# A change to a kernel

A Trainium2 kernel in raw Bass. Each change is traced through the code before it is run; then its result is given, and at the end why.

## The inputs

From the reference program:

~~~python
D_MODEL = 1024
BATCH = 1
SEQ = 512
DEPTH = 1
GRID_W = 64
CTX_LEN = 256
RET_HEADS = 4
RET_DK = D_MODEL // RET_HEADS
RET_DV = 2 * D_MODEL // RET_HEADS
RET_CHUNK = 128
DIFF_DH = 64
DIFF_HEADS = D_MODEL // (2 * DIFF_DH)
DIFF_DV = 2 * DIFF_DH
Q_BLOCK = 128
N_EXPERTS = 32
TOP_K = 4
D_FF = D_MODEL
SWIGLU_LIMIT = 7.0
SWIGLU_ALPHA = 1.702
MOE_BLOCK = 128
ROPE_BASE = 10000.0
EPS = 1e-6
RET_QK_W = RET_HEADS * RET_DK
RET_V_W = RET_HEADS * RET_DV
DIFF_QK_W = DIFF_HEADS * 2 * DIFF_DH
DIFF_V_W = DIFF_HEADS * DIFF_DV
IN_SPLITS = (RET_QK_W, RET_QK_W, RET_V_W, RET_V_W, DIFF_QK_W, DIFF_QK_W, DIFF_V_W, D_MODEL, D_MODEL)
IN_COLS = sum(IN_SPLITS)
kernel_name = "hybrid_retention_diffattn_moe_dit_block"
_drawn_inputs = setup_inputs
def setup_inputs(seed: int = 0) -> dict:
    key = jax.random.key(seed)
    ks = jax.random.split(key, 32)
    f32 = jnp.float32
    nrm = lambda k, shape, s: jax.random.normal(k, shape, f32) * s
    decay_base = jnp.asarray(np.log(2.0 ** (5 + np.arange(RET_HEADS)) - 1.0), f32)
    return {
        "x": nrm(ks[0], (BATCH, SEQ, D_MODEL), 1.0),
        "c": nrm(ks[1], (BATCH, D_MODEL), 1.0),
        "ctx": nrm(ks[2], (BATCH, CTX_LEN, D_MODEL), 1.0),
        "c_ctx": nrm(ks[3], (D_MODEL,), 1.0),
        "norm1_g": 1.0 + nrm(ks[4], (DEPTH, D_MODEL), 0.1),
        "norm2_g": 1.0 + nrm(ks[5], (DEPTH, D_MODEL), 0.1),
        "w_mod": nrm(ks[6], (DEPTH, D_MODEL, 6 * D_MODEL), 0.5 * D_MODEL ** -0.5),
        "b_mod": nrm(ks[7], (DEPTH, 6 * D_MODEL), 0.02),
        "w_in": nrm(ks[8], (DEPTH, D_MODEL, IN_COLS), D_MODEL ** -0.5),
        "ret_decay_logit": decay_base[None, None, :] + nrm(ks[9], (DEPTH, 2, RET_HEADS), 0.1),
        "ret_norm_g": 1.0 + nrm(ks[10], (DEPTH, RET_HEADS, RET_DV), 0.1),
        "diff_q_norm_g": 1.0 + nrm(ks[11], (DEPTH, DIFF_DH), 0.1),
        "diff_k_norm_g": 1.0 + nrm(ks[12], (DEPTH, DIFF_DH), 0.1),
        "diff_lambda": nrm(ks[13], (DEPTH, 4, DIFF_DH), 0.1),
        "diff_norm_g": 1.0 + nrm(ks[14], (DEPTH, DIFF_DV), 0.1),
        "w_br_ret": nrm(ks[15], (DEPTH, RET_V_W, D_MODEL), RET_V_W ** -0.5),
        "w_br_diff": nrm(ks[16], (DEPTH, DIFF_V_W, D_MODEL), DIFF_V_W ** -0.5),
        "w_out": nrm(ks[17], (DEPTH, D_MODEL, D_MODEL), D_MODEL ** -0.5),
        "router_w": nrm(ks[18], (DEPTH, D_MODEL, N_EXPERTS), D_MODEL ** -0.5),
        "router_b": nrm(ks[19], (DEPTH, N_EXPERTS), 0.01),
        "exp_w1": nrm(ks[20], (DEPTH, N_EXPERTS, D_MODEL, 2 * D_FF), D_MODEL ** -0.5),
        "exp_b1": nrm(ks[21], (DEPTH, N_EXPERTS, 2 * D_FF), 0.02),
        "exp_w2": nrm(ks[22], (DEPTH, N_EXPERTS, D_FF, D_MODEL), D_FF ** -0.5),
        "exp_b2": nrm(ks[23], (DEPTH, N_EXPERTS, D_MODEL), 0.02),
    }
def setup_inputs(seed=0):
    import zlib
    import numpy as np
    out = dict(_drawn_inputs(seed))
    spreads = {}
    factors = {'ret_norm_g': 3.147,
     'diff_q_norm_g': 5.822,
     'diff_k_norm_g': 6.012,
     'diff_lambda': 8.0,
     'diff_norm_g': 2.776,
     'router_b': 4.099,
     'exp_b1': 8.0,
     'exp_b2': 8.0}
    for name, (base, spread) in spreads.items():
        noise = np.random.default_rng([zlib.crc32(name.encode()), seed]).standard_normal(out[name].shape)
        drawn = base * np.exp(spread * noise) if base else spread * noise
        out[name] = __import__('jax').numpy.asarray(drawn.astype(out[name].dtype))
    for name, factor in factors.items():
        out[name] = (out[name] * factor).astype(out[name].dtype)
    return out
~~~

## The kernel

This version passes the check below. Parts that the changes do not touch are left out, as marked.

~~~python
import math
from contextlib import ExitStack
import concourse.bass as bass
from concourse import mybir
F32 = mybir.dt.float32
F32R = mybir.dt.float32r
BF16 = mybir.dt.bfloat16
I32 = mybir.dt.int32
U32 = mybir.dt.uint32
ALU = mybir.AluOpType
ACT = mybir.ActivationFunctionType
AX = mybir.AxisListType
P = 128
# ... lines 14 to 16 left out
LT = L // P
# ... lines 18 to 20 left out
TT = T // P
COL = 512
KH = 4
NRAW = 2
# ... lines 25 to 32 stand in the diff
GRID_W = 64
GRID_H = L // GRID_W
DH = 64
HG = 4
GROUPS = 2
N_EXPERTS = 32
TOP_K = 4
# ... lines 40 to 44 left out
H = P // 2
SLOTS_H = L // H
FULL, REST = divmod(L * TOP_K, (SLOTS_H - 1) * H + 1)
OVER = FULL * (SLOTS_H - 2) + max(0, (REST - 1) // H - 1)
MAX_BLOCKS = N_EXPERTS + OVER
# ... lines 50 to 75 left out
MOE0, MOE_N = OUT0 + 4, 12
FIRST = 8
FIRST_DOWN, LAST_DOWN = (0, 1, 2), (3,)
C_ID = 0
C_TRI = C_ID + P
C_WIN = C_TRI + P
WIN = 2 * L - P
C_ROPE_R = C_WIN + WIN
# ... lines 84 to 90 left out
N_CONST = C_EYE3 + N_EXPERTS
# ... lines 92 to 100 left out
A_XN = 4096
A_GFB, A_GAB, A_A2B, A_SH2B = 8192, 9216, 10240, 11264
A_H2T = 0
A_HT = 12288
A_BSRC = 2048
A_GAP = 13312
# ... lines 107 to 113 stand in the diff
QK_BANKS = (1, 2, 3, 4)
def extra_k_bank(h):
    return 1 if h else 0
# ... lines 117 to 139 left out
def chunk(i, j):
    return j if isinstance(i, int) and i == 0 else i * MOE_N - (MOE_N - FIRST) + j
def rounds(i, j):
    first = (j if isinstance(i, int) and i == 0 else j - (MOE_N - FIRST)) % ERAW
    before = (first < MOD_SLOTS) + (first + MOD_SLOTS < MOD_N) + (first in OUT_RAW[::3])
    if isinstance(i, int) and i == 0:
# ... lines 146 to 149 left out
def raw_slot(i, j):
    return j % ERAW if isinstance(i, int) and i == 0 else (j - (MOE_N - FIRST)) % ERAW
# ... lines 152 to 171 left out
def build(nc, a, scratch):
    mod_d, h2_d, list_d, acc_d, accr_d = scratch
    ctx = ExitStack()
    with ctx:
# ... lines 176 to 179 left out
        cst = sb("cst", [P, N_CONST])
        raw_at = (nc.sbuf_base + 31) // 32 * 32
        raw = sb("raw", [P, RSLOTS, KH, COL])
        piece_parts = nc.alloc_sbuf_tensor_at("piece_parts", [P, 2, D], F32R, offset=raw_at + 4 * 2 * KH * COL)
        whi = sb("whi", [P, NSPL, KH, COL], F32R)
        wlo = sb("wlo", [P, NSPL, KH, COL], F32R)
# ... lines 186 to 189 left out
        ar_at = (nc.sbuf_base + 31) // 32 * 32
        ar = sb("ar", [P, A_WORDS])
        v_high = nc.alloc_sbuf_tensor_at("v_high", [P, TT, DV], F32R, offset=ar_at + 4 * A_V)
        v_low = nc.alloc_sbuf_tensor_at("v_low", [P, TT, DV], F32R, offset=ar_at + 4 * A_RAWQK)
# ... lines 194 to 199 stand in the diff
        ones = sb("ones", [P, 16])
        ss = sb("ss", [P, 16])
        sm = sb("sm", [P, 16])
        rs = sb("rs", [P, 16])
        rs2 = sb("rs2", [P, 8])
        half = sb("half", [P, 16])
# ... lines 206 to 211 left out
        nmx = sb("nmx", [P, 2, 2])
# ... lines 213 to 216 left out
        def F(off, *shape):
            n = 1
            for s in shape:
                n *= s
            v = ar[:, off:off + n]
            if len(shape) == 1:
                return v
            names = "abc"[:len(shape)]
            return v.rearrange("p (%s) -> p %s" % (" ".join(names), " ".join(names)),
                               **{names[k]: shape[k] for k in range(len(shape) - 1)})
        ps = ctx.enter_context(nc.psum_tensor("ps", [P, 8, 512], F32))
        psf = ps[:, :, :].rearrange("p b n -> p (b n)")
        ident = cst[:, C_ID:C_ID + P]
# ... lines 230 to 244 left out
        e_hi = sem("e_hi")
        e_lo = sem("e_lo")
        e_used = sem("e_used")
# ... lines 248 to 323 left out
        n2_done = sem("n2_done")
# ... lines 325 to 338 left out
        listed = sem("listed")
# ... lines 340 to 343 left out
        gathered = sem("gathered")
# ... lines 345 to 349 left out
        cur_ready = sem("cur_ready")
# ... lines 351 to 356 left out
        glu_done = sem("glu_done")
# ... lines 358 to 374 left out
        bias_lo = sem("bias_lo")
        stored = sem("stored")
        gate_buf = [F(A_TMP, 2, COL)[:, c % 2, :] for c in range(KC)] + [F(A_OY + c % 7 * COL, COL) for c in range(KC)]
        hh = [h[:, :, :].rearrange("p a b -> p (a b)").rearrange("p (s k n) -> p s k n", s=3, k=KH) for h in (hhi, hlo)]
        bias = [hh[0][:, 2, q, :] for q in range(2)]
        sel, sel2, fold = (hh[0][:, 2, 2, k * P:(k + 1) * P] for k in range(3))
        bias2 = hh[0][:, 2, 3, :]
        low_bank = [hh[1][H:P, 2, k, :] for k in range(KH)]
        low_banks = hh[1][H:P, 2, :, :]
        out_w = [[w[:, 0:KC, L:T], v[:, 0], v[:, 1], w[:, 0:KH, 0:L]] for w, v in ((hhi, whi), (hlo, wlo))]
# ... lines 385 to 387 left out
        mod_hl = [(yhi[:, :, :], ylo[:, :, :]), (whi[:, 1], wlo[:, 1]), mod_h, (yhi[:, :, :], ylo[:, :, :])]
        crow = F(A_XT, P)[0:2 * KC, :]
        piece = raw[:, 2, :, :].rearrange("p k n -> p (k n)").rearrange("p (a n) -> p a n", a=2)
        piece_acc, piece_b = (raw[:, 3, 2 * k:2 * k + 2, :].rearrange("p k n -> p (k n)") for k in range(2))
# ... lines 392 to 399 stand in the diff
        count_i = sb("count_i", [1, 2], I32)
        cur = sb("cur", [P, 2], I32)
        cur_of = [sb(f"cur{k}", [P, 2], I32) for k in range(2)]
        nxt = sb("nxt", [P, 2], I32)
        half_rows = sb("half_rows", [P, 2], I32)
        soon = sb("soon", [P, 2], I32)
        lamt = F(A_GAP, 4, DH)
        linit = F(A_GAP + 4 * DH, N_EXPERTS, 2).bitcast(I32)
        lgt = F(A_GAP + 4 * DH + 2 * N_EXPERTS, 4, 8)
        lgx = F(A_GAP + 4 * DH + 2 * N_EXPERTS + 32, 8)
        rt = [A_RT]
# ... lines 411 to 422 left out
        gate = R(LT, TOP_K)
        gsum = R(LT, 2)
        logit = R(LT, N_EXPERTS)
        onehot = R(LT * TOP_K, N_EXPERTS)
        mask3 = R(LT, N_EXPERTS)
        slot = R(LT * TOP_K)
        junk32 = R(N_EXPERTS)
        lrow = R(LT * TOP_K).bitcast(I32)
        lval = R(LT * TOP_K, 2).bitcast(I32)
# ... lines 432 to 435 left out
        slots_i = F(A_SLOTS + P, P).bitcast(I32)
        earlier = F(A_SLOTS + 2 * P, LT, N_EXPERTS)
        place1 = F(A_SLOTS + 3 * P, LT, 2)
        first = F(A_SLOTS + 3 * P + 2 * LT, 2, 2)
# ... lines 440 to 446 stand in the diff
        b2 = F(A_GAB, COL)
        q_high, k_high = yhi[:, 2:4, :], ylo[:, 2:4, :]
        ret_q, ret_k = F(A_QT, 2, L), F(A_KT, 2, T)
# ... lines 450 to 456 left out
        def _(sp):
            def load(src, base, per, i, j, cols=COL):
                m = base - RET0 + j - NRAW + 1
                if isinstance(i, int) and per * i + base - RET0 + j < NRAW:
# ... lines 461 to 466 left out
                if cols != COL:
                    dst = dst.rearrange("p k (s n) -> p (k s) n", n=cols)
# ... lines 469 to 474 left out
            sp.dma_start(cst[:, C_ID:C_ID + P], a["consts"][:, C_ID:C_ID + P]).then_inc(s_cvec, 16)
# ... lines 476 to 565 left out
            for t in range(LT):
                sp.dma_start(F(A_XN, LT, D)[:, t, :], a["x"][t * P:(t + 1) * P, :]).then_inc(s_x[t // 2], 16)
# ... lines 568 to 571 left out
            for r in range(4):
                sp.dma_start(F(A_BSRC, D)[32 * r:32 * r + 32, :], a["exp_b1"][:, r // 2 * D:(r // 2 + 1) * D]).then_inc(b_loaded, 16)
            def one(e):
                return slice(e, e + 1) if isinstance(e, int) else bass.ds(e, 1)
            def load_w1(e, i, j):
# ... lines 577 to 581 left out
                sp.dma_start(e_raw[raw_slot(i, j)], a["exp_w1"][one(e), j * P:(j + 1) * P, :].rearrange(
                    "o p n -> p (o n)")).then_inc(e_loaded[raw_slot(i, j)], 16)
            def load_w2(e, i, j, k):
                sp.wait_ge(e_lo, chunk(i, j) - ERAW + 1)
                sp.dma_start(e_raw[raw_slot(i, j)].rearrange("p (a n) -> p a n", a=2),
                             a["exp_w2"][one(e), k * 2 * P:(k + 1) * 2 * P, :].rearrange(
                                 "o (a p) n -> p (o a) n", p=P)).then_inc(e_loaded[raw_slot(i, j)], 16)
            for j in range(RSLOTS - 1):
                load_w1(0, 0, j)
            for t in range(LT):
                sp.wait_ge(xn_done, 2 * t + 2)
                sp.dma_start(a["out"][t * P:(t + 1) * P, :], F(A_XN, LT, D)[:, t, :]).then_inc(stored, 16)
# ... lines 594 to 600 left out
                sp.wait_ge(n2_done, t + 1)
# ... lines 602 to 622 left out
            end = sp.value_load(count_i[0:1, 1:2], min_val=N_EXPERTS - 1, max_val=MAX_BLOCKS - 1)
# ... lines 624 to 629 left out
            sp.wait_ge(stored, 16 * LT)
        @block.gpsimd
        def _(pool):
# ... lines 633 to 668 left out
            for k in range(3):
                if k == 2:
                    pool.wait_ge(hi_made, 1)
                    pool.dma_start(cst[:, P:N_CONST], a["consts"][:, P:N_CONST]).then_inc(s_const, 16)
# ... lines 673 to 712 left out
            def list_tile(t, k0=0, k1=TOP_K):
                pool.wait_ge(route_ready, t + 1)
                for n in range(t * TOP_K + k0, t * TOP_K + k1):
                    pool.indirect_dma_start(list_d, bass.IndirectOffsetOnAxis(ap=lrow[:, n:n + 1], axis=0),
                                            lval[:, n, :], None).then_inc(listed, 16)
            def gather(rows, half=False):
                pool.indirect_dma_start(F(A_XG, D)[0:H] if half else F(A_XG, D), None, h2_d,
                                        bass.IndirectOffsetOnAxis(ap=rows, axis=0),
                                        bounds_check=L - 1, oob_is_err=False).then_inc(gathered, 16)
# ... lines 722 to 733 left out
            pool.tensor_copy(cur_of[0][:, :], firsti[:, 0, :]).then_inc(cur_ready, 1)
            pool.wait_ge(xt_turned, 2)
            pool.wait_ge(gathered, 16)
            gather(firsti[:, 1, 0:1])
            pool.wait_ge(listed, 16 * LT * TOP_K)
# ... lines 739 to 753 left out
            def next_gather(i, place2, made, half):
                pool.wait_ge(xt_turned, i * 2 + 4)
                pool.wait_ge(gathered, i * 16 + 32)
# ... lines 757 to 762 left out
            def rows_of(i, place, half, buf):
# ... lines 764 to 767 left out
                if buf is None:
                    if not isinstance(i, int) or i > FIRST_LATE:
                        pool.tensor_copy(cur[0:H, :], soon[0:H, :]).then_inc(cur_ready, 1)
                        pool.wait_ge(cur_ready, i)
# ... lines 772 to 775 left out
                else:
                    pool.tensor_copy(cur_of[buf][0:m, :], entries(place, half)).then_inc(cur_ready, 1)
# ... lines 778 to 796 left out
            pool.wait_ge(stored, 16 * LT)
# ... lines 798 to 806 left out
            end = pool.value_load(count_i[0:1, 1:2], min_val=N_EXPERTS - 1, max_val=MAX_BLOCKS - 1)
            halves = a["out"].rearrange("t (c n) -> (t c) n", c=2)
            def last_rows():
                pool.wait_ge(pool_m, end * 2 + 1)
# ... lines 811 to 815 left out
                pool.wait_ge(pool_m, end * 2 + 3)
                pool.wait_ge(gathered, n_items * 16 + 32)
                hold()
                for c in range(2):
                    pool.wait_ge(half_out, c + 1)
                    if c == 0:
                        pool.wait_ge(y_added, end * 16)
# ... lines 823 to 828 left out
        def _(act):
            def hi(base, per, i, j):
# ... lines 831 to 834 left out
                act.activation(whi[:, j % NSPL, :, :], raw[:, s, :, :], ACT.Copy).then_inc(hi_made, 1)
# ... lines 836 to 845 left out
            def x_keep(t):
                for q in range(2):
                    act.wait_ge(x_turned, 2 * t + q + 1 + (2 if t >= LT else 0))
                    act.activation(F(A_XT, KC, T)[:, 4 * q:4 * q + 4, t * P:(t + 1) * P],
                                   ps[:, 4 + 2 * (t % 2) + q, :].rearrange("p (c n) -> p c n", c=4),
                                   ACT.Copy).then_inc(x_kept, 1)
# ... lines 852 to 854 left out
            def mod_high(j):
# ... lines 856 to 858 left out
                act.activation(mod_hl[j - PLAIN][0], mod_slot[j % MOD_SLOTS], ACT.Copy).then_inc(mod_hi, 1)
# ... lines 860 to 919 left out
            def k_out(h):
                raw_out(2)
                raw_out(3)
                act.activation(F(A_KT, 2, T)[:, :, L:T], ps[:, extra_k_bank(h), :].rearrange("p (c n) -> p c n", c=2),
                               ACT.Copy).then_inc(qk_out, 1)
            def tile_out(n, bank):
                act.activation(rawt[:, n % TT, :], ps[:, bank, :], ACT.Copy).then_inc(q_raw, 1)
# ... lines 927 to 947 left out
            for h in range(RET_HEADS):
# ... lines 949 to 954 left out
                act.activation(q_high, ret_q, ACT.Copy).then_inc(qk_out, 1)
                act.activation(k_high, ret_k[:, :, 0:L], ACT.Copy).then_inc(qk_out, 1)
                act.activation(k_ctx[:, :, :], ret_k[:, :, L:T], ACT.Copy).then_inc(qk_out, 1)
                hi(*DIFF, b + 2)
                for t in range(TT):
                    tile_end(b, DONE_HEAD * h, t, TT)
                    act.activation(v_high[:, t, :], ps[:, V_BANKS[t], :], ACT.Copy).then_inc(v_hi, 1)
# ... lines 962 to 1005 left out
            def merged_high(c):
# ... lines 1007 to 1011 left out
                act.activation(mhi[c], F(A_ACC, KC, L)[:, c, :], ACT.Copy, scale=0.5).then_inc(m_hi, 1)
            for g in range(GROUPS):
                b = K_AT[g]
                def turned_q(n):
# ... lines 1016 to 1018 left out
                    act.activation(dst, ps[:, TURN_BANKS[g][n % 2], :].rearrange("p (c n) -> p c n", c=HG),
                                   ACT.Copy).then_inc(q_out, 1)
# ... lines 1021 to 1026 left out
                def turned_out(u, hf):
                    k0, k1 = TURN_CUTS[hf]
                    act.wait_ge(at_turned, at(g, 2 * NU, 2 * u + hf + 1))
                    act.activation(F(A_AT, 2, T)[:, u % 2, k0:k1], psf[:, TURN0:TURN0 + k1 - k0],
                                   ACT.Copy).then_inc(at_out, 1)
# ... lines 1032 to 1050 left out
                for n, t in enumerate(V_SEQ[g]):
                    tile_end(b + 2, DONE_V[g], n, TT)
                    act.activation(F(A_DV, TT, 512)[:, t, :], ps[:, K_BANKS[g][t], :],
                                   ACT.Copy).then_inc(dv_out, 1)
# ... lines 1055 to 1088 left out
            def out_high(k):
# ... lines 1090 to 1097 left out
                act.activation(out_w[0][k], out_raw(k), ACT.Copy).then_inc(hi_made, 1)
# ... lines 1099 to 1108 left out
            def row_squares(t):
# ... lines 1110 to 1112 left out
                act.activation(F(A_TH, D), F(A_XN, LT, D)[:, t, :], ACT.Square,
# ... lines 1114 to 1118 left out
            def x_columns(t, q):
# ... lines 1120 to 1122 left out
                act.wait_ge(h2_turned, n + 1)
                act.activation(F(A_H2T, 2, KC, P)[:, t % 2, 4 * q:4 * q + 4, :],
                               ps[:, n, :].rearrange("p (c n) -> p c n", c=4), ACT.Copy).then_inc(h2_out, 1)
# ... lines 1126 to 1136 stand in the diff
                m = H if half else P
                for q in range(2):
                    act.wait_ge(xt_turned, n * 2 + q + 1)
                    act.activation(xthi[:, 4 * q:4 * q + 4, 0:m],
                                   ps[:, q, 0:4 * m].rearrange("p (c n) -> p c n", c=4), ACT.Copy).then_inc(xt_hi, 1)
            def one_hot(to, i):
                e = i if isinstance(i, int) and i < 2 else act.value_load(
                    items_i[0:1, bass.ds(i + ITEMS, 1)], min_val=0, max_val=N_EXPERTS - 1)
                col = slice(C_EYE3 + e, C_EYE3 + e + 1) if isinstance(e, int) else bass.ds(e + C_EYE3, 1)
                return act.activation(to, cst[:, col].broadcast_to((P, P)), ACT.Copy)
            def write_sel(i):
                if not (isinstance(i, int) and i == 0):
                    act.wait_ge(sel_used, i)
                one_hot(sel, i).then_inc(sel_ready, 1)
            def write_sel2(i):
                if not (isinstance(i, int) and i == 0):
                    act.wait_ge(sel2_used, i)
                one_hot(sel2, i).then_inc(sel2_ready, 1)
            def glu(i):
                act.wait_ge(e_used, chunk(i, FIRST - 1) + 1)
                act.activation(F(A_GS, D), psf[:, 2 * COL:4 * COL], ACT.Silu, scale=ALPHA).then_inc(glu_done, 1)
            def glu_half(n):
                act.wait_ge(up_full, n * 2 + 1)
                act.activation(F(A_GS, D)[0:H], psf[0:H, 2 * COL:4 * COL], ACT.Silu, scale=ALPHA).then_inc(glu_done, 1)
            def act_high(i, half, halves=(0, 1)):
                m = H if half else P
                for hf in halves:
                    act.wait_ge(act_turned, i * 2 + hf + 1)
                    act.activation(acthi[:, 4 * hf:4 * hf + 4, 0:m],
                                   ps[:, act_bank(i, hf), 0:4 * m].rearrange("p (c n) -> p c n", c=4),
                                   ACT.Copy, scale=1.0 / ALPHA).then_inc(act_hi, 1)
            def lower_up(i):
                act.wait_ge(e_used, chunk(i, FIRST - 1) + 1)
                for c in range(2):
                    act.activation(low_banks[:, 2 * c:2 * c + 2, :], ps[H:P, 2 + 2 * c:4 + 2 * c, :],
                                   ACT.Copy).then_inc(up_low, 1)
            def lower_y(i):
# ... lines 1174 to 1200 stand in the diff
            row_squares(1)
            x_columns(0, 0)
            x_columns(0, 1)
# ... lines 1204 to 1215 left out
            hi_e(0, 0)
            hi_e(0, 1)
            act.wait_ge(b_loaded, 64)
            bsrc = F(A_BSRC, D)
            act.activation(bsrc[64:128, :], bsrc[64:128, :], ACT.Identity, bias=ones[64:128, 0:1]).then_inc(bias_hi, 1)
            act.wait_ge(bias_hi, 1)
            for q in range(2):
                act.activation(bias[q], bsrc[:, q * COL:(q + 1) * COL], ACT.Copy).then_inc(bias_hi, 1)
            write_sel(0)
            write_sel2(0)
            hi_e(0, 2)
            x_high(0)
# ... lines 1228 to 1238 stand in the diff
                hi_e(1, j)
            act.activation(fold[H:P, 0:H], ident[H:P, H:P], ACT.Copy).then_inc(ones_made, 1)
            act.activation(fold[H:P, H:P], ident[H:P, 0:H], ACT.Copy).then_inc(ones_made, 1)
            act.sem_inc(y_out, 1)
            act.sem_inc(y_low, WIDE)
            write_sel(1)
# ... lines 1245 to 1253 left out
            end = act.value_load(count_i[0:1, 1:2], min_val=N_EXPERTS - 1, max_val=MAX_BLOCKS - 1)
            def last_high():
                write_sel2(end)
                act_high(end, True, (0,))
                hi_e(end + 1, AHEAD)
                lower_y(end - 1)
                act_high(end, True, (1,))
                hi_e(end + 1, AHEAD + 1)
                for c in range(2):
                    act.wait_ge(half_summed, c + 1)
                    act.activation(low_bank[2 + c], ps[H:P, 2 + c, :], ACT.Copy).then_inc(half_low, 1)
            extra_blocks(act, n_items, lambda i: item(i, True, True, True, True, i - WIDE), last_high)
        @block.vector
        def _(dve):
# ... lines 1268 to 1287 left out
            cols = ct[:, :, :].rearrange("p a k -> p k a")
            st.did(V.tensor_copy(c4[:, :, 0:2], cols))
            st.wait()
            V.tensor_tensor(c4[:, :, 2:4], cols, c4[:, :, 0:2].bitcast(F32), ALU.subtract).then_inc(c_made, 1)
# ... lines 1292 to 1758 left out
            def scale_rows(t, c0=0, c1=2):
                cols = slice(c0 * COL, c1 * COL)
                dve.wait_ge(xn_done, 2 * t + c1)
                tl.did(V.tensor_tensor(ht[t][:, cols], xn[:, t, cols], F(A_A2B, D)[:, cols], ALU.mult))
            def shift_rows(t):
                dve.wait_ge(n2_rstd, t + 1)
                tl.wait()
                V.scalar_tensor_tensor(out=ht[t], in0=ht[t], scalar=rs[:, t:t + 1], in1=F(A_SH2B, D),
                                       op0=ALU.mult, op1=ALU.add).then_inc(n2_done, 1)
# ... lines 1768 to 1803 left out
            def gates_of(t):
                n0, n1 = t * TOP_K, (t + 1) * TOP_K
# ... lines 1806 to 1809 left out
                tl.did(V.tensor_copy(lval[:, n0:n1, 0:1],
                                     cst[:, C_TOK + t:C_TOK + t + 1].unsqueeze(1).broadcast_to((P, TOP_K, 1))))
                tl.wait()
                tl.did(V.tensor_tensor(prod, of_tile(onehot, t),
                                       lvf[:, n0:n1, 1:2].broadcast_to((P, TOP_K, N_EXPERTS)), ALU.mult))
# ... lines 1815 to 1825 left out
            def place(t):
                n0, n1 = t * TOP_K, (t + 1) * TOP_K
                dve.wait_ge(dense_ready, t + 1)
                tl.did(V.tensor_tensor(prod, of_tile(onehot, t),
                                       ps[:, 2 * t, 64:96].unsqueeze(1).broadcast_to((P, TOP_K, N_EXPERTS)), ALU.mult))
# ... lines 1831 to 1833 left out
                V.scalar_tensor_tensor(out=lrow[:, n0:n1], in0=slot[:, n0:n1], scalar=float(N_EXPERTS),
                                       in1=topf[:, t, 0:TOP_K], op0=ALU.mult, op1=ALU.add).then_inc(route_ready, 1)
            def lo_e(i, j):
# ... lines 1837 to 1843 stand in the diff
            tl.did(V.tensor_copy(dense[:, :, 0:1], ones[:, 0:LT].unsqueeze(2)))
            tl.did(V.tensor_copy(dense[:, :, 1:2], cst[:, C_TOK:C_TOK + LT].unsqueeze(2)))
            tl.did(V.tensor_scalar(pad[:, 0:1], cst[:, C_TOK:C_TOK + 1], float(L), None, ALU.add))
            tl.did(V.tensor_scalar(pad[:, 1:2], cst[:, C_TOK:C_TOK + 1], -1.0, float(-L), ALU.mult, ALU.add))
# ... lines 1848 to 1852 left out
            tl.did(V.tensor_scalar(first_key, cst[0:E, C_EXP:C_EXP + 1], -65536.0, 131072.0, ALU.mult, ALU.add))
            tl.did(V.tensor_scalar(first_row, iota[0:E], -65536.0, 131072.0, ALU.mult, ALU.add))
            tl.did(V.tensor_scalar(key_add, cst[0:E, C_EXP:C_EXP + 1], -1.0, float(E - 1), ALU.mult, ALU.add))
            tl.did(V.tensor_scalar(row_add, iota[0:E], -1.0, float(E - 1), ALU.mult, ALU.add))
            tl.did(V.tensor_scalar(small[0:E, 10:11], ones[0:E, 0:1], float(E), None, ALU.mult))
# ... lines 1858 to 1950 left out
            def x_low(n, half=False):
                m, to = (H, xthi[:, :, H:P]) if half else (P, xtlo)
                for q in range(2):
                    dve.wait_ge(xt_hi, n * 2 + q + 1)
                    V.tensor_tensor(to[:, 4 * q:4 * q + 4, :], ps[:, q, 0:4 * m].rearrange("p (c n) -> p c n", c=4),
                                    xthi[:, 4 * q:4 * q + 4, 0:m].bitcast(F32), ALU.subtract).then_inc(xt_lo, 1)
            gs, ac = F(A_GS, D), F(A_AC, D)
            def activate(i, between):
                dve.wait_ge(e_used, chunk(i, FIRST - 1) + 1)
                V.tensor_scalar(ac, psf[:, 4 * COL:6 * COL], 1.0 - LIMIT, 1.0 + LIMIT, ALU.max,
                                ALU.min).then_inc(moe_step, 1)
                between()
                dve.wait_ge(glu_done, i + 1)
                dve.wait_ge(moe_step, i + 1)
                V.scalar_tensor_tensor(out=ac, in0=gs, scalar=GLU_TOP, in1=ac, op0=ALU.min,
                                       op1=ALU.mult).then_inc(act_done, 1)
            def activate_half(i, n, between):
                dve.wait_ge(up_full, n * 2 + 2)
                V.tensor_scalar(ac[0:H], psf[0:H, 4 * COL:6 * COL], 1.0 - LIMIT, 1.0 + LIMIT, ALU.max,
                                ALU.min).then_inc(moe_step, 1)
                between()
                dve.wait_ge(glu_done, i + 1)
                dve.wait_ge(moe_step, i + 1)
                V.scalar_tensor_tensor(out=ac[0:H], in0=gs[0:H], scalar=GLU_TOP, in1=ac[0:H], op0=ALU.min,
                                       op1=ALU.mult).then_inc(act_done, 1)
# ... lines 1976 to 1984 left out
            def give_y(i, last, buf):
                dve.wait_ge(cur_ready, i + 1)
                if not isinstance(i, int) or i:
                    dve.wait_ge(y_added, i * 16)
                dve.wait_ge(e_used, last + 1)
                V.scalar_tensor_tensor(out=F(A_Y, D), in0=psf[:, 6 * COL:8 * COL],
                                       scalar=cur_of[buf][:, 1:2].bitcast(F32), in1=F(A_GFB, D), op0=ALU.mult,
                                       op1=ALU.mult).then_inc(y_out, 1)
            def give_half(i, n, buf):
                dve.wait_ge(cur_ready, i + 1)
                if buf is not None:
                    dve.wait_ge(y_added, i * 16)
                dve.wait_ge(y_full, n)
                scale = (cur if buf is None else cur_of[buf])[0:H, 1:2].bitcast(F32)
# ... lines 1999 to 2023 stand in the diff
            x_low(0)
            for j in range(1, KH):
                lo_e(0, j)
            dve.wait_ge(ones_made, 5)
            dve.wait_ge(bias_hi, 3)
            for q in range(2):
                V.scalar_tensor_tensor(out=bias[q], in0=bias[q].bitcast(F32), scalar=low_rows[:, 0:1],
                                       in1=F(A_BSRC, D)[:, q * COL:(q + 1) * COL], op0=ALU.mult,
                                       op1=ALU.add).then_inc(bias_lo, 1)
# ... lines 2033 to 2035 left out
            for j in range(KH, FIRST):
                lo_e(0, j)
            for j in range(LT - 2):
                lo_e(1, j)
            activate(0, lambda: None)
            x_low(1)
            for j in range(LT - 2, AHEAD):
                lo_e(1, j)
# ... lines 2044 to 2050 left out
            dve.wait_ge(items_ready, 2)
            n_items = dve.value_load(count_i[0:1, 0:1], min_val=N_EXPERTS, max_val=MAX_BLOCKS)
            end = dve.value_load(count_i[0:1, 1:2], min_val=N_EXPERTS - 1, max_val=MAX_BLOCKS - 1)
            def last_low():
# ... lines 2055 to 2061 stand in the diff
                    dve.wait_ge(half_full, c + 1)
                    V.scalar_tensor_tensor(out=gs[0:H, c * COL:(c + 1) * COL], in0=ps[0:H, 2 + c, :],
                                           scalar=soon[0:H, 1:2].bitcast(F32), in1=F(A_GFB, D)[0:H, c * COL:(c + 1) * COL],
                                           op0=ALU.mult, op1=ALU.mult).then_inc(half_out, 1)
            extra_blocks(dve, n_items, lambda i: item(i, True, True, True, True, None, i - WIDE, i - 1), last_low)
        @block.tensor
        def _(pe):
# ... lines 2069 to 2072 left out
            def proj_tokens(base, per, i, j0, tiles, bank, ready=None, half=None, xh=None, xl=None,
# ... lines 2074 to 2076 left out
                for kh in range(2):
# ... lines 2078 to 2085 left out
                    for kq, t in order:
# ... lines 2087 to 2090 left out
                        wh, wl = whi[:, j % NSPL, kq, :], wlo[:, j % NSPL, kq, :]
# ... lines 2092 to 2102 left out
            def branch(base, per, i, j0, done, ready, bank, free=None):
                for jj in range(2):
# ... lines 2105 to 2108 left out
                    for f, kq in order:
# ... lines 2110 to 2113 left out
                        wh = whi[:, j % NSPL, kq, f * P:(f + 1) * P]
                        wl = wlo[:, j % NSPL, kq, f * P:(f + 1) * P]
# ... lines 2116 to 2121 left out
            def gates(j0, bank, ready, between=None):
                for kh in range(2):
# ... lines 2124 to 2127 left out
                    for kq, f in order:
# ... lines 2129 to 2131 left out
                        wh = whi[:, j % NSPL, kq, f * P:(f + 1) * P]
                        wl = wlo[:, j % NSPL, kq, f * P:(f + 1) * P]
# ... lines 2134 to 2195 left out
            def head_qk(h, s):
# ... lines 2197 to 2199 left out
                for kk in range(KC):
# ... lines 2201 to 2211 left out
                    for c in range(2):
                        wh, wl = sh[:, kk, c * P:(c + 1) * P], sl[:, kk, c * P:(c + 1) * P]
                        o = ps[:, QK_BANKS[2 * s + c], :]
                        first, end = kk == 0, kk == KC - 1
# ... lines 2216 to 2432 left out
            def out_part(t, c, kh):
# ... lines 2434 to 2436 left out
                for kq in range(KH):
                    kk = KH * kh + kq
                    o = ps[:, 2 * t + c, :]
                    wh, wl = out_columns(out_w[0], k, kq), out_columns(out_w[1], k, kq)
# ... lines 2441 to 2548 left out
            mm(ps[0:1, 3, 6 * E:6 * E + 1], n_more, ones[0:E, 0:1], True, True).then_inc(route_step, 1)
# ... lines 2550 to 2555 left out
            def turn_x(half=False):
                m = H if half else P
                for q in range(2):
                    for c in range(4):
                        k = 4 * q + c
                        last = pe.transpose(ps[:, q, c * m:(c + 1) * m], F(A_XG, D)[0:m, k * P:(k + 1) * P],
                                            ident[0:m, 0:m])
                    last.then_inc(xt_turned, 1)
            def turn_act(i, half=False):
                m = H if half else P
                if isinstance(i, int) and i == 0:
                    keep_busy(4, act_bank(i, 0))
                pe.wait_ge(act_done, i + 1)
                for hf in range(2):
                    if not (isinstance(i, int) and i == 0):
# ... lines 2571 to 2573 left out
                    for c in range(4):
                        last = pe.transpose(ps[:, act_bank(i, hf), c * m:(c + 1) * m],
                                            F(A_AC, 2, COL)[0:m, hf, c * P:(c + 1) * P], ident[0:m, 0:m])
# ... lines 2577 to 2581 left out
            def up(i, half=False, between=None):
                pe.wait_ge(e_lo, chunk(i, 0) + 1)
                late = isinstance(i, int) and i == 0
                for kk in range(KC):
                    if kk:
                        pe.wait_ge(e_lo, chunk(i, kk) + 1)
                    if late and kk == KH:
                        pe.wait_ge(xt_lo, 2)
                        pe.wait_ge(bias_lo, 2)
# ... lines 2591 to 2597 stand in the diff
                            last = mm(o, xtlo[:, kk, :], wh, False, kk == KC - 1)
                    last.then_inc(e_used, 1)
                    if kk == KH:
                        pe.wait_ge(sel_ready, i + 1)
                        hold()
                        for b in range(4):
                            last = add_bias(sel, ps[:, 2 + b, :], b // 2, bias[b % 2], half)
# ... lines 2605 to 2614 stand in the diff
                    last = mm(o, actlo[:, kk, :], wh, False, kk == KC - 1)
                return last
            def down(i, at_i, half, chunks):
                if 0 in chunks:
                    pe.wait_ge(act_lo, i * 2 + 2)
                    pe.wait_ge(y_out, i + 1)
                    if isinstance(i, int) and i == 0:
                        pe.wait_ge(b2_lo, 1)
                for k in chunks:
                    j = FIRST + k
# ... lines 2625 to 2631 stand in the diff
                        hold()
                        for c in range(2):
                            last = add_bias(sel2, ps[:, 6 + c, :], c, bias2, half)
                        last.then_inc(sel2_used, 1)
# ... lines 2636 to 2647 left out
                last.then_inc(y_full, 1)
            def item(i, half_b, half_a, half, half_n, n=None, n_b=None):
                if not (isinstance(i, int) and i == 1):
# ... lines 2651 to 2657 stand in the diff
                pe.wait_ge(act_lo, i * 2)
                if half_n:
                    hold()
                turn_x(half_n)
# ... lines 2662 to 2672 left out
            pe.wait_ge(gathered, 16)
# ... lines 2674 to 2677 left out
            pe.wait_ge(gathered, 32)
# ... lines 2679 to 2691 left out
            end = pe.value_load(count_i[0:1, 1:2], min_val=N_EXPERTS - 1, max_val=MAX_BLOCKS - 1)
            def last_down():
                down(end - 1, end, True, LAST_DOWN)
                turn_act(end, True)
                for k, c in ((0, 0), (0, 1), (1, 0), (1, 1), (2, 0), (3, 0), (2, 1), (3, 1)):
                    if c == 0:
                        if k % 2 == 0:
# ... lines 2699 to 2705 stand in the diff
                        if c == 0:
                            pe.wait_ge(sel2_ready, end + 1)
                            hold()
                        add_bias(sel2, ps[:, 2 + c, :], c, bias2, True)
                    if (k, c) == (0, 1):
                        fold_y(end)
# ... lines 2712 to 2726 left out
def constants(np):
# ... lines 2728 to 2731 left out
    c[:, C_WIN:C_WIN + WIN] = np.arange(WIN)[None, :] - (L - P) - p[:, None]
# ... lines 2733 to 2780 left out
~~~

## The check

Each version is built for the chip and then run in the instruction-level simulator with its race detector on. The run must end, and the outputs must be finite and agree with the reference within bounds. A version can fail by a data race, a semaphore race, a deadlock, NaN or inf, wrong values, a read of memory that it has not written, or a refusal by the build. The simulator fills memory that was never written with NaN and refuses most reads of bytes that still belong to an earlier tile. The race detector takes semaphore waits and drains, with what follows from them, as order. Queue order serves between TensorE's matmuls and transposes, except in the row-tile case below; on another engine it does not order a compute instruction's write after an earlier compute instruction's read, whatever the distance. It also counts as data races, when nothing orders them, two engines on one PSUM bank and 32-partition quadrant, reads included; two matmuls from different row tiles of one tiling mode into one bank and quadrant; and two Pool instructions in which different Q7 cores both read or both write the same 16 partitions, the cores being counted from each operand's start partition. A wait on an engine's compute instruction covers its earlier compute instructions. Most reads of SBUF or PSUM bytes last written under another tensor's name are refused, padding included.

## Change 1, to the kernel above

~~~diff
--- before.py
+++ after.py
@@ -25,8 +25,9 @@
 RSLOTS = 4
 NSPL = 2
 ERAW = 6
-ESPL = 4
+ESPL = 6
 AHEAD = 2
+TURNED_AT, GIVE_AT = 5, 7
 RET_HEADS = 4
 DK = D // RET_HEADS
 DV = 2 * D // RET_HEADS
@@ -107,7 +108,8 @@
 A_RT = 15872
 A_EW = 10240
 A_PICK, A_SLOTS = 14336, 15360
-A_XG, A_Y, A_GS, A_TH, A_AC = 0, 1024, 2048, 3072, 9216
+A_XG, A_Y, A_GS, A_TH, A_AC = 0, 1024, 14848, 3072, 9216
+A_SPLIT = (A_XN, A_BSRC), (A_XN + 2048, A_RT)
 MOD_A = 2 * D // COL
 V_BANKS = (5, 6, 7, 0, 1, 2)
 G_BANKS = (3, 4, 5, 6)
@@ -194,6 +196,8 @@
         q_low = nc.alloc_sbuf_tensor_at("q_low", [P, 2, L], F32R, offset=ar_at + 4 * A_QT)
         k_low = nc.alloc_sbuf_tensor_at("k_low", [P, 2, T], F32R, offset=ar_at + 4 * A_KT)
         k_ctx = nc.alloc_sbuf_tensor_at("k_ctx", [P, 2, C], F32R, offset=ar_at + 4 * (A_TMP + 2 * L))
+        e_more = [[nc.alloc_sbuf_tensor_at(f"e_more{w}{k}", [P, KH, COL], F32R, offset=ar_at + 4 * A_SPLIT[w][k])
+                   for k in range(2)] for w in range(2)]
         ct = sb("ct", [P, 2, KC])
         mcols = sb("mcols", [P, 5, KC])
         c4 = sb("c4", [P, KC, 4], F32R)
@@ -392,8 +396,8 @@
         e_raw = [raw[:, k, :, :] for k in range(RSLOTS)] + [F(A_EW + k * KH * COL, KH, COL) for k in range(2)]
         flat = lambda v: v.rearrange("p k n -> p (k n)")
         e_raw = [flat(v) for v in e_raw]
-        e_whi = [flat(v) for v in (whi[:, 0, :, :], whi[:, 1, :, :], hh[0][:, 0], hh[0][:, 1])]
-        e_wlo = [flat(v) for v in (wlo[:, 0, :, :], wlo[:, 1, :, :], hh[1][:, 0], hh[1][:, 1])]
+        e_whi = [flat(v) for v in (whi[:, 0, :, :], whi[:, 1, :, :], hh[0][:, 0], hh[0][:, 1], *(m[:, :, :] for m in e_more[0]))]
+        e_wlo = [flat(v) for v in (wlo[:, 0, :, :], wlo[:, 1, :, :], hh[1][:, 0], hh[1][:, 1], *(m[:, :, :] for m in e_more[1]))]
         mhi = [yhi[:, c, :] if c < KH else hhi[:, c, 0:L] for c in range(KC)]
         mlo = [ylo[:, c, :] if c < KH else hlo[:, c, 0:L] for c in range(KC)]
         items_i = sb("items_i", [1, 2 * ITEMS], I32)
@@ -440,7 +444,7 @@
         pad = F(A_SLOTS + 3 * P + 2 * LT + 4, 4)
         pick = F(A_PICK, LT, 2, P)
         list_half = F(A_PICK, SLOTS_H * N_EXPERTS, 2)[0:H].bitcast(I32)
-        list_wide = F(A_PICK + 2 * SLOTS_H * N_EXPERTS, N_EXPERTS, 2).bitcast(I32)
+        list_wide = cst[:, C_WIN:C_WIN + 2 * N_EXPERTS].rearrange("p (e w) -> p e w", w=2).bitcast(I32)
         prod = F(A_SLOTS + P, TOP_K, N_EXPERTS)
         ht = [F(A_HT, 2, D)[:, 0, :], F(A_HT, 2, D)[:, 1, :]] + [
             raw[:, RSLOTS - 1, :, :].rearrange("p k n -> p (k n)")[:, k * D:(k + 1) * D] for k in range(2)]
@@ -1126,11 +1130,16 @@
             def hi_e(i, j):
                 if isinstance(i, int) and i == 0 and j < ESPL:
                     act.wait_ge(tile_done, DONE_OUT + 2 * LT)
+                    if j == KH:
+                        act.wait_ge(n2_done, LT)
+                        act.wait_ge(stored, 16 * LT)
+                    if j == KH + 1:
+                        act.wait_ge(bias_lo, 2)
                 else:
                     act.wait_ge(e_used, chunk(i, j) - ESPL + 1)
                 s = raw_slot(i, j)
                 act.wait_ge(e_loaded[s], rounds(i, j) * 16 + 16)
-                act.activation(e_whi[j % ESPL], e_raw[s], ACT.Copy).then_inc(e_hi, 1)
+                act.activation(e_whi[s], e_raw[s], ACT.Copy).then_inc(e_hi, 1)
             xthi = yhi[:, 0:2, :].rearrange("p a (k n) -> p (a k) n", n=P)
             acthi = ylo[:, 0:2, :].rearrange("p a (k n) -> p (a k) n", n=P)
             def x_high(n, half=False):
@@ -1174,27 +1183,26 @@
                 act.wait_ge(e_used, chunk(i + 1, MOE_N - 1) + 1)
                 act.activation(low_banks[:, 0:2, :], ps[H:P, 6:8, :], ACT.Copy).then_inc(y_low, 1)
             def item(i, half_b, half_a, half, half_n, n=None):
-                for j in range(AHEAD, ESPL):
+                for j in range(AHEAD, TURNED_AT):
                     hi_e(i, j)
-                if not (isinstance(i, int) and i == 1):
-                    write_sel2(i - 1)
                 if half_b:
                     lower_y(i - 2)
                 act_high(i - 1, half_a)
-                for j in range(ESPL, MOE_N - 1):
+                if not (isinstance(i, int) and i == 1):
+                    write_sel2(i - 1)
+                for j in range(TURNED_AT, MOE_N):
                     hi_e(i, j)
-                write_sel(i + 1)
                 if half:
                     lower_up(i)
-                    hi_e(i, MOE_N - 1)
                     x_high(i + 1, half_n)
+                    hi_e(i + 1, 0)
                     glu_half(n)
                 else:
                     glu(i)
-                    hi_e(i, MOE_N - 1)
+                    hi_e(i + 1, 0)
                     x_high(i + 1, half_n)
-                for j in range(AHEAD):
-                    hi_e(i + 1, j)
+                write_sel(i + 1)
+                hi_e(i + 1, 1)
             def item_at(i):
                 item(i, *(narrow(i + d) for d in range(-2, 2)), nth(i))
             row_squares(0)
@@ -1228,11 +1236,13 @@
             hi_e(0, 3)
             act.wait_ge(b2_loaded, 64)
             act.activation(bias2, b2, ACT.Copy).then_inc(b2_hi, 1)
-            for j in range(ESPL, FIRST):
+            for j in range(KH, FIRST):
                 hi_e(0, j)
             for j in range(LT - 2):
                 hi_e(1, j)
-            act.activation(junk32[:, 0:1], ones[:, 0:1], ACT.Silu)
+            act.activation(nmx[:, 0, 0:1], ones[:, 0:1], ACT.Silu)
+            act.wait_ge(gathered, 32)
+            act.wait_ge(cur_ready, 1)
             glu(0)
             x_high(1)
             for j in range(LT - 2, AHEAD):
@@ -1837,7 +1847,9 @@
                 s = raw_slot(i, j)
                 dve.wait_ge(e_hi, chunk(i, j) + 1)
                 dve.wait_ge(e_loaded[s], rounds(i, j) * 16 + 16)
-                V.tensor_tensor(e_wlo[j % ESPL], e_raw[s], e_whi[j % ESPL].bitcast(F32),
+                if isinstance(i, int) and i == 0 and j == KH + 1:
+                    dve.wait_ge(listed, 16 * LT * TOP_K)
+                V.tensor_tensor(e_wlo[s], e_raw[s], e_whi[s].bitcast(F32),
                                 ALU.subtract).then_inc(e_lo, 1)
             dve.wait_ge(ones_made, 2)
             tl.did(V.tensor_copy(slots1, slots_i))
@@ -1999,25 +2011,25 @@
                 V.scalar_tensor_tensor(out=F(A_Y, D)[0:H], in0=psf[0:H, 6 * COL:8 * COL], scalar=scale,
                                        in1=F(A_GFB, D)[0:H], op0=ALU.mult, op1=ALU.mult).then_inc(y_out, 1)
             def item(i, half_b, half_a, half, half_n, buf_b, n=None, n_b=None):
-                for j in range(AHEAD, ESPL):
+                for j in range(AHEAD, TURNED_AT):
                     lo_e(i, j)
                 act_low(i - 1, half_a)
+                for j in range(TURNED_AT, GIVE_AT):
+                    lo_e(i, j)
                 if half_b:
                     give_half(i - 2, n_b, buf_b)
                 elif not isinstance(i, int) or i > 1:
                     give_y(i - 2, chunk(i - 1, MOE_N - 1), buf_b)
-                for j in range(ESPL, MOE_N - 1):
+                for j in range(GIVE_AT, MOE_N):
                     lo_e(i, j)
                 if half:
-                    lo_e(i, MOE_N - 1)
                     x_low(i + 1, half_n)
-                    activate_half(i, n, lambda: lo_e(i + 1, 0))
+                    lo_e(i + 1, 0)
+                    activate_half(i, n, lambda: lo_e(i + 1, 1))
+                else:
+                    activate(i, lambda: lo_e(i + 1, 0))
+                    x_low(i + 1, half_n)
                     lo_e(i + 1, 1)
-                else:
-                    activate(i, lambda: lo_e(i, MOE_N - 1))
-                    x_low(i + 1, half_n)
-                    for j in range(AHEAD):
-                        lo_e(i + 1, j)
             def item_at(i):
                 item(i, *(narrow(i + d) for d in range(-2, 2)), i % 2 if i < N_EXPERTS else None, nth(i),
                      nth(i - 2) + 1 + WIDE)
@@ -2055,7 +2067,7 @@
                 act_low(end, True, (0,))
                 act_low(end, True, (1,))
                 give_half(end - 1, end, None)
-                for j in range(AHEAD, ESPL):
+                for j in range(AHEAD, MOE_N - FIRST):
                     lo_e(end + 1, j)
                 dve.wait_ge(pool_m, end * 2 + 1)
                 for c in range(2):
@@ -2591,7 +2603,7 @@
                     for b in range(4):
                         o = ps[:, 2 + b, :]
                         cols = slice(b * COL, (b + 1) * COL)
-                        wh, wl = e_whi[kk % ESPL][:, cols], e_wlo[kk % ESPL][:, cols]
+                        wh, wl = e_whi[raw_slot(i, kk)][:, cols], e_wlo[raw_slot(i, kk)][:, cols]
                         mm(o, xthi[:, kk, :], wh, kk == 0, False)
                         last = mm(o, xthi[:, kk, :], wl, False, half and kk == KC - 1)
                         if not half:
@@ -2605,10 +2617,10 @@
                         last.then_inc(sel_used, 1)
                     if between:
                         between(kk)
-            def down_chunk(j, kk, o, c, half):
+            def down_chunk(s, kk, o, c, half):
                 q = kk % 2
                 cols = slice(q * D + c * COL, q * D + (c + 1) * COL)
-                wh, wl = e_whi[j % ESPL][:, cols], e_wlo[j % ESPL][:, cols]
+                wh, wl = e_whi[s][:, cols], e_wlo[s][:, cols]
                 mm(o, acthi[:, kk, :], wh, kk == 0, False)
                 last = mm(o, acthi[:, kk, :], wl, False, half and kk == KC - 1)
                 if not half:
@@ -2625,7 +2637,7 @@
                     pe.wait_ge(e_lo, chunk(at_i, j) + 1)
                     for q in range(2):
                         for c in range(2):
-                            last = down_chunk(j, 2 * k + q, ps[:, 6 + c, :], c, half)
+                            last = down_chunk(raw_slot(at_i, j), 2 * k + q, ps[:, 6 + c, :], c, half)
                     last.then_inc(e_used, 1)
                     if k == 0:
                         pe.wait_ge(sel2_ready, i + 1)
@@ -2651,7 +2663,7 @@
                     down(i - 2, i - 1, half_b, LAST_DOWN)
                     turn_act(i - 1, half_a)
                 def fold_before(kk):
-                    if half_b and kk == 1:
+                    if half_b and kk == 2:
                         fold_y(n_b)
                 up(i, half, fold_before)
                 pe.wait_ge(gathered, i * 16 + 32)
@@ -2699,7 +2711,7 @@
                             pe.wait_ge(act_lo, end * 2 + k // 2 + 1)
                         pe.wait_ge(e_lo, chunk(end + 1, k) + 1)
                     for q in range(2):
-                        last = down_chunk(k, 2 * k + q, ps[:, 2 + c, :], c, True)
+                        last = down_chunk(raw_slot(end + 1, k), 2 * k + q, ps[:, 2 + c, :], c, True)
                     if k == MOE_N - FIRST - 1:
                         last.then_inc(half_summed, 1)
                     if k == 0:
~~~

### Trace

1. The hunks, in order.
- ESPL 4 to 6; new TURNED_AT=5, GIVE_AT=7.
- A_GS moves from 2048 to 14848; A_SPLIT = (4096, 2048), (6144, A_RT=15872).
- Four new F32R tensors `e_more`, [P,4,512] = 2048 words each, placed over `ar`.
- e_whi and e_wlo gain slots 4 and 5.
- `list_wide` moves from ar to `cst[:, C_WIN:C_WIN+64]`.
- hi_e: new waits on n2_done, stored, bias_lo; slot is now raw_slot.
- ACT item reordered; ACT prologue: dummy Silu goes to nmx, waits on gathered and cur_ready before glu(0).
- lo_e: waits on listed at (0,5); slot is raw_slot.
- DVE item reordered; last_low bound is MOE_N-FIRST.
- PE up and down_chunk use raw_slot; fold_y moves to kk==2.

2. Slot arithmetic. chunk(0,j)=j for j 0..7; chunk(1,j)=8+j; chunk(i,j)=12i-4+j. raw_slot(1,j)=(j-4)%6: (1,0) gives 2 = 8%6, (1,4) gives 0 = 12%6. Since 12i is a multiple of 6, slot = chunk%6 on every trip. The wait `e_used >= chunk-5` frees chunk-6, the previous holder of the slot. Writer and reader both index by raw_slot. e_wlo follows through e_hi. Consistent.

3. Word ranges in ar.
- whi4: 4096..6144, xn tiles 0-1.
- whi5: 2048..4096, which holds A_BSRC (2048..3072) and A_TH (3072..4096), and nothing of A_Y (1024..2048).
- wlo4: 6144..8192, xn tiles 2-3.
- wlo5: 15872..17920, the route region. Whether A_WORDS reaches 17920 is in left-out lines.
- gs: 14848..15872, ending exactly at A_RT. It overlaps A_PICK (14336..) and A_SLOTS (15360..).
- e_raw 4,5: 10240..14336, clear of all of these.

4. whi4, first write at hi_e(0,4). The earlier readers of xn on printed lines are the store DMAs (`stored >= 64`), scale_rows on DVE (before shift_rows, `n2_done >= 4` covers earlier DVE work) and ACT's row_squares. Does `pool.wait_ge(stored, 16*LT)` precede a read of xn in SBUF? Lines 798-806 are left out; the printed Pool code works on a["out"].

5. whi5, first write at hi_e(0,5), after `bias_lo >= 2`. The DVE reads of bsrc increment bias_lo, and DVE waited `bias_hi >= 3`, so ACT's reads of bsrc are covered too. A_TH was written by row_squares, ordered as in step 4. A_H2T covers 0..2048 only. Deadlock? DVE does lo_e(0,1..3), then waits ones_made 5 and bias_hi 3, then the bias ops. bias_hi is raised before hi_e(0,2). The two printed ones_made increments (fold) come after hi_e(0,5). If the value 5 needed those, ACT and DVE would block each other. In the passing code hi_e(0,4) waits `e_used >= 1` and hi_e(1,0) waits `e_used >= 5`; PE's kk==4 step waits `bias_lo >= 2` before raising e_used to 5. If hi_e(1,0) runs before the fold writes, ones_made 5 already could not depend on them. Both loops, range(LT-2) and range(LT-2, AHEAD), with LT=4 put hi_e(1,0) and hi_e(1,1) before them. So 5 is reached without the folds; no cycle.

6. wlo5 over the route tensors, written by lo_e(0,5) after `listed >= 256`. That covers the indirect DMAs reading lrow and lval. junk32's later ACT write was moved to nmx. Could other R tensors be read later, for example in the item planning? Names such as n_more feed `route_step` matmuls; DVE waits items_ready only at a later line. If any planning tensor in R is read after lo_e(0,5), the read meets bytes under the name e_more11. Lines 411-422, 432-435 and 1858-1950 are left out, so this cannot be settled. The listed increments come from Pool after route_ready(4), which DVE raises earlier. No cycle is visible.

7. gs over A_PICK and A_SLOTS. glu(0) writes 14848..15872. list_half spans 14336..14336+8·32·2 = 14848, ending exactly at gs. list_wide formerly began at 14848 and is moved away. `first` sits at 15360+384+8 = 15752, `pad` at 15756. Pool reads firsti in the cur_of[0] copy (`cur_ready >= 1`) and in the second gather (`gathered >= 32`); both new waits cover these. Is `gathered >= 32` ambiguous? The third gather waits `gathered >= 32` itself before issue, so only one is in flight. cur_ready increments come from one Pool stream. pick, earlier and prod were used by routing, finished before the first gather or before lo_e(0,7), which e_used 8 covers. Readers of pad after this point are not printed.

8. list_wide in the C_WIN columns 256..320 of cst. Same tensor name cst. The window is used in retention, far earlier, and the list load follows `listed >= 256`. The load lines are left out. C_EYE3 and C_TOK lie elsewhere.

9. Steady-state deadlock, item i=2, base chunk 20. PE order: down(0, last) consumes chunk(1,11)=19, turn_act(1), up(2) chunks 20..27, turn_x, down first chunks 28..30. ACT does hi_e(2,2..4), chunks 22..24, needing e_used 17..19, that is chunks up to 18, done in PE item 1. Then act_high(1) needs turn_act(1), which follows chunk 19; hi_e(1,11) and lo_e(1,11) were issued in item 1, needing e_used 14. hi_e(2,5..11), chunks 25..31, need e_used 20..26: chunks up to 25, in up(2). up needs sel_ready 3 at kk==4: write_sel(2) was issued at the end of ACT item 1. It waits sel_used 2 from up(1). Fine. lower_up(2) needs e_used 28. hi_e(3,0), chunk 32, needs e_used 27. x_high(3) needs turn_x, which waits `act_lo >= 4` from act_low(1), early in DVE item 2. hi_e(3,1) needs e_used 28.
write_sel2(1) waits sel2_used 1, raised in item 1's down(0); its consumer down(1) is late in item 2.

10. DVE with half_b. give_half(i-2) waits y_full, from fold_y at kk==2 of up(i), which needs lo chunks 0..2 of i: issued. But lo_e(i,5), lo_e(i,6) now precede it; lo_e(i,6) needs hi_e(i,6), e_used through chunk(i,0), done before the fold. fold_y needs lower_y(i-2), which waits chunk(i-1,11), earlier on ACT. PE stalls at kk==7 until give finishes; give does not depend on it. give_y still precedes down's `y_out >= i+1`. In the half branch x_low(i+1) precedes activate_half; x_high needs turn_x after up(i), whose chunks were all issued.

11. Tail. last_low covers j=2,3 as before. last_down uses raw_slot(end+1,k) with a register value; raw_slot's non-int branch depends on j alone, giving slots 2..5. hi_e(end+1,2..3) waits e_used through chunk(end,9), reached before.

12. Weighing. Slot indices, counts and orderings close on the printed lines. The riskiest new access is lo_e(0,5) writing e_more11 over A_RT, closed for the DMA readers by `dve.wait_ge(listed, 16 * LT * TOP_K)`; some other readers there are unprinted, as are some of those under gs. A fault there could be a race, a stale-name read or wrong values. The forecast is a pass.

Verdict before the run: it passes the check (chance of passing: 62 in 100).

### Result

The version passed the check. It also gave the right result on a Trainium2 chip.

## Why change 1 passed

A near version failed with a data race:

~~~text
RaceCondition: Single-core race (core 0)
WRITE(ar) without proper synchronization with prior op READ(ar) which is Pool instruction #154, but this WRITE is only synchronized with Pool instructions through #140.
Prior Instruction I-1236 :  PL TensorCopy out=[dt.int32@cur0_set:[[2, 128], [1, 2]]] in=[dt.int32@ar_set+15752:[[17920, 128], [1, 2]]]  update:S[cur_ready]++1
Current Instruction I-3023 : ACT Activation wait:S[e_used]>=8 out=[dt.float32@ar_set+14848:[[17920, 128], [1, 1024]]] in=[dt.float32@ps_set+1024:[[4096, 128], [1, 1024]], 0, 1.702, 0] func=ActivationFunctionType.Silu  update:S[glu_done]++1
  F
~~~

From that version to this one:

~~~diff
--- before.py
+++ after.py
@@ -1243,4 +1243,5 @@
             act.activation(nmx[:, 0, 0:1], ones[:, 0:1], ACT.Silu)
             act.wait_ge(gathered, 32)
+            act.wait_ge(cur_ready, 1)
             glu(0)
             x_high(1)
~~~

The weakest place was `gs`. The change moves `A_GS` to 14848, so `glu(0)` writes words 14848..15872 of `ar`, over `first` at 15360+384+8 = 15752. The near version's message names exactly this pair: Pool's `TensorCopy` into `cur0` reading `ar_set+15752` (I-1236, likely `pool.tensor_copy(cur_of[0][:, :], firsti[:, 0, :]).then_inc(cur_ready, 1)`), and ACT's Silu writing 1024 words at `ar_set+14848` (I-3023).

The rule is the race detector's: a write after another engine's read needs a semaphore wait covering that read's completion. `act.wait_ge(gathered, 32)` counts the completion of the second gather DMA. That DMA is only issued behind the copy on Pool's queue, and the message shows the write synchronized with Pool through #140 while the copy is #154. The added `act.wait_ge(cur_ready, 1)` waits on the increment attached to the copy itself, which orders the Silu after it.

Before the change `gs` sat at 2048..3072, clear of `first`, so no such wait was needed. The Trainium skill, "Trainium Architecture — The Big Picture", states that engines synchronize only through semaphores and that unsynchronized access to shared memory is a real hazard. The near version on a chip: not run.

The trace in hindsight. The forecast was right. Step 7 decided it: it computed `first` at 15752 under `gs` and matched `cur_ready >= 1` to Pool's copy. Step 12 ranked lo_e(0,5) as riskiest instead; the near run points at `gs`.

Steps 4, 6, 7 and 8 rested on left-out lines; step 5 assumed LT=4, which the message's offset 15752 confirms, and its loop placement is printed. The message's row step of 17920 settles step 3: `ar` ends exactly where wlo5 ends (15872+2048). The pass settles, for the checker, the unprinted readers under `A_RT` and `gs`, including `pad`, and shows no cycle through `ones_made`.

To carry over. When a scratch buffer is moved onto words that earlier small tensors occupy, list each earlier reader and check that the first write waits on that reader's own increment or on that of a later compute instruction of its engine, or is ordered after it by what follows from other waits and drains. The completion of a DMA issued later on the same Pool queue did not cover an earlier Pool compute read here.
